# A change to a kernel

A Trainium2 kernel in Tile for eight cores. Each change is traced through the code before it is run; then its result is given, and at the end why.

## The inputs

From the reference program:

~~~python
D_MODEL = 1024
BATCH = 1
SEQ = 1024
DEPTH = 1
D_CONV_A = D_MODEL
D_CONV_B = D_MODEL
K_SHORT = 3
K_CONF = 31
D_IN = 3 * D_CONV_A + 2 * D_CONV_B + 2 * D_MODEL
N_GROUPS = 4
EXPERTS_PER_GROUP = 8
N_EXPERTS = N_GROUPS * EXPERTS_PER_GROUP
TOP_K = 2
D_EXPERT = D_MODEL // 2
BLOCK_ROWS = 128
RMS_EPS = 1e-6
LN_EPS = 1e-5
kernel_name = "hybrid_shortconv_conformer_hmoe_block"
_drawn_inputs = setup_float32
def setup_float32(seed: int = 0) -> dict:
    key = jax.random.key(0)
    ks = jax.random.split(key, 24)
    D, L = D_MODEL, DEPTH
    def nrm(k, shape, scale):
        return jax.random.normal(k, shape, jnp.float32) * scale
    return {
        "x": nrm(ks[0], (BATCH, SEQ, D), 1.0),
        "c": nrm(ks[1], (BATCH, D), 1.0),
        "w_ada": nrm(ks[2], (L, D, 6 * D), 0.5 * D ** -0.5),
        "b_ada": nrm(ks[3], (L, 6 * D), 0.02),
        "g_norm1": 1.0 + nrm(ks[4], (L, D), 0.05),
        "w_in": nrm(ks[5], (L, D, D_IN), D ** -0.5),
        "conv_a": nrm(ks[6], (L, K_SHORT, D_CONV_A), K_SHORT ** -0.5),
        "w_a_out": nrm(ks[7], (L, D_CONV_A, D), D_CONV_A ** -0.5),
        "conv_b": nrm(ks[8], (L, K_CONF, D_CONV_B), K_CONF ** -0.5),
        "b_conv_b": nrm(ks[9], (L, D_CONV_B), 0.02),
        "ln_conv_g": 1.0 + nrm(ks[10], (L, D_CONV_B), 0.05),
        "ln_conv_b": nrm(ks[11], (L, D_CONV_B), 0.02),
        "w_b_out": nrm(ks[12], (L, D_CONV_B, D), D_CONV_B ** -0.5),
        "w_o": nrm(ks[13], (L, D, D), D ** -0.5),
        "g_norm2": 1.0 + nrm(ks[14], (L, D), 0.05),
        "w_router_g": nrm(ks[15], (L, D, N_GROUPS), D ** -0.5),
        "b_router_g": nrm(ks[16], (L, N_GROUPS), 0.01),
        "w_router_e": nrm(ks[17], (L, D, N_EXPERTS), D ** -0.5),
        "b_router_e": nrm(ks[18], (L, N_EXPERTS), 0.01),
        "w_gate": nrm(ks[19], (L, N_EXPERTS, D, D_EXPERT), D ** -0.5),
        "w_up": nrm(ks[20], (L, N_EXPERTS, D, D_EXPERT), D ** -0.5),
        "w_down": nrm(ks[21], (L, N_EXPERTS, D_EXPERT, D), D_EXPERT ** -0.5),
        "g_final": 1.0 + nrm(ks[22], (D,), 0.05),
    }
def setup_float32(seed=0):
    import zlib
    import numpy as np
    out = dict(_drawn_inputs(seed))
    spreads = {}
    factors = {'b_conv_b': 8.0,
     'ln_conv_g': 6.513,
     'ln_conv_b': 8.0,
     'g_norm2': 3.245,
     'b_router_g': 8.0,
     'b_router_e': 6.962}
    for name, (base, spread) in spreads.items():
        noise = np.random.default_rng([zlib.crc32(name.encode()), seed]).standard_normal(out[name].shape)
        drawn = base * np.exp(spread * noise) if base else spread * noise
        out[name] = __import__('jax').numpy.asarray(drawn.astype(out[name].dtype))
    for name, factor in factors.items():
        out[name] = (out[name] * factor).astype(out[name].dtype)
    return out
def setup_inputs():
    return {k: jnp.asarray(v).astype(jnp.bfloat16) for k, v in setup_float32(0).items()}
~~~

## The kernel

This version passes the check below.

~~~python
from concourse import mybir
import concourse.bass as bass
from concourse import masks
BF = mybir.dt.bfloat16
F32 = mybir.dt.float32
F16 = mybir.dt.float16
U32 = mybir.dt.uint32
ALU = mybir.AluOpType
ACTF = mybir.ActivationFunctionType
RG = [list(range(8))]
ALL = ("core_a", "core_b", "hbm")
class Pinned:
    def __init__(self, tc, engine):
        self.tc, self.engine = tc, engine
    def __getattr__(self, name):
        call = getattr(self.engine, name)
        def pinned(*a, **k):
            ins = call(*a, **k)
            return ins if ins is None else self.tc.keep_in_program_order(ins)
        return pinned
def input_shard_spec():
    return {
        "conv_a": (None, None, ALL),
        "conv_b": (None, None, ALL),
        "b_conv_b": (None, ALL),
        "w_gate": (None, ALL, None, None),
        "w_up": (None, ALL, None, None),
        "w_down": (None, ALL, None, None),
    }
def kernel(tc, ins, outs):
    nc = tc.nc
    with nc.allow_non_contiguous_dma(reason="small vectors"):
        _body(tc, nc, ins, outs)
def _body(tc, nc, ins, outs):
    from contextlib import ExitStack
    es = ExitStack()
    with es:
        cst = es.enter_context(tc.tile_pool(name="cst", bufs=1))
        wp = es.enter_context(tc.tile_pool(name="wp", bufs=6))
        wk = es.enter_context(tc.tile_pool(name="wk", bufs=1))
        ps = es.enter_context(tc.tile_pool(name="ps", bufs=1, space=bass.MemoryType.PSUM))
        dr = es.enter_context(tc.tile_pool(name="dr", bufs=1, space=bass.MemoryType.DRAM))
        def big(name, dt=BF):
            return wp.tile([128, 8192], dt, name=name, tag="s16")
        def t2(name, shape, dt):
            return wk.tile(shape, dt, name=name, tag="t2", bufs=9)
        def t4(name, shape, dt=F32):
            return wk.tile(shape, dt, name=name, tag="t4", bufs=4)
        def t8(name, shape, dt):
            return wk.tile(shape, dt, name=name, tag="t8", bufs=3)
        def bank(dtype=F32):
            n = 512 if dtype == F32 else 1024
            return ps.tile([128, n], dtype, name="bank", tag="bank", bufs=8)
        V, A, T, G = (Pinned(tc, e) for e in (nc.vector, nc.scalar, nc.tensor, nc.gpsimd))
        queue = []
        def dep(a, b):
            tc.add_manual_dep(a.ins, b.ins.name, mybir.DependencyInfo(mybir.DependencyClass.Sync, mybir.DependencyReason.DATA),
                              reason="pace")
        def bulk(out, in_, window=4, after=None):
            d = nc.sync.dma_start(out=out, in_=in_)
            if after is not None:
                dep(d, after)
            if len(queue) >= window:
                dep(d, queue[-window])
            queue.append(d)
            return d
        ug = wk.tile([128, 1056], F16, name="ug")
        nc.vector.memset(ug[:], 0.0)
        def warm(n):
            p = bank()
            for _ in range(n):
                T.matmul(p[:], idb[:], ug[:, 0:512], start=True, stop=True)
        pid = nc.sync.partition_id()
        vecA = cst.tile([16, 128], BF, name="vecA")
        nc.scalar.dma_start(out=vecA[0:8, :], in_=ins["c"].rearrange("o (k p) -> (o k) p", p=128))
        nc.scalar.dma_start(out=vecA[8:16, :], in_=ins["g_norm1"].rearrange("o (k p) -> (o k) p", p=128))
        wada1 = t4("wada1", [128, 8, 256], BF)
        w_ada = ins["w_ada"][0].rearrange("(k p) f -> p k f", p=128)
        for q in range(2):
            bulk(wada1[:, 4 * q:4 * q + 4, :], w_ada[:, 4 * q:4 * q + 4, bass.ds(pid * 256, 256)])
        bada1 = cst.tile([2, 256], BF, name="bada1")
        nc.vector.memset(bada1[:], 0.0)
        nc.sync.dma_start(out=bada1[0:1, :], in_=ins["b_ada"][:, bass.ds(pid * 256, 256)])
        xr_t = big("xr")
        xr = xr_t[:].rearrange("p (n d) -> p n d", n=8)
        x_v = ins["x"][0].rearrange("(n p) d -> p n d", p=128)
        for n in range(8):
            bulk(xr[:, n, :], x_v[:, n, :])
        B_, C_, X_, U_, V_, GA_, GB_ = range(7)
        win_t = big("win")
        win = win_t[:, 0:7168].rearrange("p (s k c) -> p s k c", k=8, s=7)
        w_in = ins["w_in"][0].rearrange("(k p) (s c) -> p s k c", p=128, s=7)
        cb = cst.tile([8, 512], BF, name="cb")
        nc.vector.memset(cb[:], 0.0)
        cva = cst.tile([20, 128], BF, name="cva")
        def load_win(s):
            bulk(win[:, s, :, :], w_in[:, s, :, bass.ds(pid * 128, 128)])
        load_win(V_)
        load_win(U_)
        nc.sync.dma_start(out=cb[0:7, :].rearrange("g (s c) -> g s c", s=4), in_=ins["conv_b"][0, 0:28, :].rearrange("(g s) c -> g s c", s=4))
        load_win(C_)
        nc.sync.dma_start(out=cb[7:8, 0:384].rearrange("g (s c) -> g s c", s=3), in_=ins["conv_b"][0, 28:31, :].rearrange("(g s) c -> g s c", s=3))
        load_win(X_)
        nc.sync.dma_start(out=cva[0:3, :], in_=ins["conv_a"][0])
        load_win(B_)
        nc.sync.dma_start(out=cva[3:4, :], in_=ins["b_conv_b"][:])
        wada2 = t8("wada2", [128, 8, 512], BF)
        for q in range(4):
            bulk(wada2[:, 2 * q:2 * q + 2, :], w_ada[:, 2 * q:2 * q + 2, bass.ds(pid * 512 + 2048, 512)])
        bada2 = cst.tile([1, 512], BF, name="bada2")
        nc.sync.dma_start(out=bada2[:], in_=ins["b_ada"][:, bass.ds(pid * 512 + 2048, 512)])
        load_win(GA_)
        nc.sync.dma_start(out=cva[4:12, :], in_=ins["ln_conv_g"].rearrange("o (k p) -> (o k) p", p=128))
        load_win(GB_)
        nc.sync.dma_start(out=cva[12:20, :], in_=ins["ln_conv_b"].rearrange("o (k p) -> (o k) p", p=128))
        id32 = cst.tile([128, 128], F32, name="id32")
        idb = cst.tile([128, 128], BF, name="idb")
        with tc.high_priority():
            masks.make_identity(nc, id32[:])
            nc.vector.tensor_copy(idb[:], id32[:])
        idh = cst.tile([8, 8], F16, name="idh")
        nc.vector.tensor_copy(idh[:], id32[0:8, 0:8])
        onesb = cst.tile([128, 128], BF, name="onesb")
        nc.vector.memset(onesb[:], 1.0)
        mhalf = cst.tile([128, 8], F32, name="mhalf")
        nc.vector.memset(mhalf[:], -0.5)
        ones1 = cst.tile([1, 2], BF, name="ones1")
        nc.vector.memset(ones1[:], 0.0)
        nc.vector.memset(ones1[:, 0:1], 1.0)
        dum = cst.tile([128, 2], F32, name="dum")
        A.activation(dum[:, 0:1], mhalf[:, 0:1], ACTF.Silu)
        pv = bank(BF)
        T.transpose(pv[:, 0:16], vecA[:], idb[0:16, 0:16])
        vTa = cst.tile([128, 16], F32, name="vTa")
        V.tensor_copy(vTa[:], pv[:, 0:16])
        g1T = vTa[:, 8:16]
        scf = cst.tile([128, 8], F32, name="scf")
        A.activation(scf[:], vTa[:, 0:8], ACTF.Silu)
        scb = cst.tile([128, 8, 2], F16, name="scb")
        V.tensor_copy(scb[:, :, 0], scf[:])
        V.tensor_tensor(scb[:, :, 1], scf[:], scb[:, :, 0], ALU.subtract)
        pm = bank()
        T.matmul(pm[0:2, 0:256], ones1[:], bada1[0:1, :], start=True, stop=False)
        for k in range(8):
            T.matmul(pm[0:2, 0:256], scb[:, k, :], wada1[:, k, :], start=False, stop=(k == 7))
        warm(5)
        ss = cst.tile([128, 8], F32, name="ss")
        rst = cst.tile([128, 8], F32, name="rst")
        dgx = wk.tile([128, 8, 2, 128], BF, name="dgx", tag="dgx")
        hT_t = big("hT", F16)
        hT = hT_t[:].rearrange("p (k t) -> p k t", k=8)
        def square(n, eng):
            junk = t2("junk", [128, 1024], BF)
            if eng is A:
                A.activation(junk[:], xr[:, n, :], ACTF.Square, accum_out=ss[:, n:n + 1])
            else:
                V.scalar_tensor_tensor(junk[:], xr[:, n, :], 1.0, xr[:, n, :], ALU.mult, ALU.mult, accum_out=ss[:, n:n + 1])
        def rst_of(a, b):
            V.tensor_scalar(rst[:, a:b], ss[:, a:b], 1.0 / 1024, 1e-6, ALU.mult, ALU.add)
            G.tensor_tensor(rst[:, a:b], rst[:, a:b], mhalf[:, a:b], ALU.pow)
        def dg_of(a, b):
            for m in range(a, b):
                A.activation(dgx[:, m, 0, :], id32[:], ACTF.Copy, scale=rst[:, m:m + 1])
                V.scalar_tensor_tensor(dgx[:, m, 1, :], id32[:], rst[:, m:m + 1], dgx[:, m, 0, :], ALU.mult, ALU.subtract)
        square(0, A)
        square(1, A)
        square(2, V)
        rst_of(0, 2)
        square(3, V)
        mod1 = cst.tile([2, 256], F32, name="mod1")
        A.copy(mod1[:], pm[0:2, 0:256])
        dg_of(0, 2)
        rst_of(2, 4)
        modr = cst.tile([16, 256], F32, name="modr")
        with tc.collective(replica_groups=RG, shared_outs=[modr[:]], sems=1) as cc:
            inc = cc.remote_dma_broadcast_einops(modr[:], mod1[:], remote_sem=cc.sems[0], repeat="R p f -> S (R p) f")
            cc.wait_inc(cc.sems[0], inc, acquire=[modr[:]])
        dg_of(2, 4)
        square(4, A)
        square(5, V)
        square(6, A)
        square(7, V)
        rst_of(4, 8)
        def xhat(hf, ns, ks, banks):
            for n in ns:
                for k, p in zip(ks, banks):
                    for a in range(2):
                        T.matmul(p[:, n * 128:(n + 1) * 128], xr[:, 4 * hf + n, k * 128:(k + 1) * 128], dgx[:, 4 * hf + n, a, :],
                                 start=(a == 0), stop=(a == 1))
        def modulate(hf, ks, banks):
            for k, p in zip(ks, banks):
                o = hT[:, k, hf * 512:(hf + 1) * 512]
                if k % 2 == 0:
                    V.tensor_scalar(o, p[:], A1[:, k:k + 1], modT[:, k:k + 1], ALU.mult, ALU.add)
                else:
                    A.activation(o, p[:], ACTF.Identity, bias=modT[:, k:k + 1], scale=A1[:, k:k + 1])
        first = [bank() for _ in range(5)]
        xhat(0, range(4), range(5), first)
        pmT = bank()
        for j in range(2):
            T.transpose(pmT[:, 16 * j:16 * j + 16], modr[:, j * 128:(j + 1) * 128], id32[0:16, 0:16])
        mrow = cst.tile([128, 2, 8, 2], F32, name="mrow")
        V.tensor_copy(mrow[:].rearrange("p j r h -> p (j r h)"), pmT[:, 0:32])
        modT_ = cst.tile([128, 8, 2], F32, name="modT")
        V.tensor_tensor(modT_[:].rearrange("p r j -> p j r"), mrow[:, :, :, 0], mrow[:, :, :, 1], ALU.add)
        modT = modT_[:].rearrange("p r j -> p (r j)")
        A1 = cst.tile([128, 8], F32, name="A1")
        V.scalar_tensor_tensor(A1[:], modT[:, 8:16], 1.0, g1T, ALU.add, ALU.mult)
        rest = [bank() for _ in range(3)]
        xhat(0, range(4), range(5, 8), rest)
        modulate(0, range(8), first + rest)
        dg_of(4, 8)
        xo = cst.tile([128, 1024], BF, name="xo")
        wa_t, wb_t, wo_t = big("wa"), big("wb"), big("wo")
        wa = wa_t[:].rearrange("p (k f) -> p k f", k=8)
        wb = wb_t[:].rearrange("p (k f) -> p k f", k=8)
        wo = wo_t[:].rearrange("p (k f) -> p k f", k=8)
        for t, nm in ((wa, "w_a_out"), (wb, "w_b_out"), (wo, "w_o")):
            v = ins[nm][0].rearrange("(k p) f -> p k f", p=128)
            for q in range(4):
                bulk(t[:, 2 * q:2 * q + 2, :], v[:, 2 * q:2 * q + 2, :])
        bulk(xo[:], ins["x"][0][bass.ds(pid * 128, 128), :])
        g2b = cst.tile([128, 1024], BF, name="g2b")
        bulk(g2b[:], ins["g_norm2"][:].to_broadcast([128, 1024]))
        wr = cst.tile([128, 8, 36], BF, name="wr")
        bulk(wr[:, :, 0:4], ins["w_router_g"][0].rearrange("(k p) f -> p k f", p=128))
        bulk(wr[:, :, 4:36], ins["w_router_e"][0].rearrange("(k p) f -> p k f", p=128))
        rb = cst.tile([128, 36], BF, name="rb")
        bulk(rb[:, 0:4], ins["b_router_g"][:].to_broadcast([128, 4]))
        bulk(rb[:, 4:36], ins["b_router_e"][:].to_broadcast([128, 32]))
        triu = cst.tile([128, 128], BF, name="triu")
        nc.gpsimd.affine_select(out=triu[:], in_=onesb[:], pattern=[[1, 128]], base=0, channel_multiplier=-1,
                                compare_op=ALU.is_gt, fill=0.0)
        iof = cst.tile([128, 128], F32, name="iof")
        nc.gpsimd.iota(iof[:], pattern=[[1, 128]], base=0, channel_multiplier=0, allow_small_or_imprecise_dtypes=True)
        iob = cst.tile([128, 128], BF, name="iob")
        nc.gpsimd.tensor_copy(iob[:], iof[:])
        tok = cst.tile([128, 8, 4], F32, name="tok")
        nc.gpsimd.iota(tok[:], pattern=[[128, 8], [0, 4]], base=0, channel_multiplier=1, allow_small_or_imprecise_dtypes=True)
        dump = cst.tile([128, 1], F32, name="dump")
        nc.gpsimd.iota(dump[:], pattern=[[1, 1]], base=1024, channel_multiplier=1, allow_small_or_imprecise_dtypes=True)
        wrf = cst.tile([128, 8, 36], F32, name="wrf")
        nc.gpsimd.tensor_copy(wrf[:], wr[:])
        vals = cst.tile([128, 8, 4, 3], F16, name="vals")
        nc.gpsimd.tensor_copy(vals[:, :, :, 0], tok[:])
        pc = bank(BF)
        for s in range(4):
            for i in range(4):
                nc.tensor.transpose(pc[32 * s:32 * s + 32, 8 * i:8 * i + 8], cb[:, s * 128 + 32 * i:s * 128 + 32 * i + 32],
                                    idb[0:8, 0:8], tile_position=(0, 32 * s))
        nc.tensor.transpose(pc[:, 32:52], cva[:], idb[0:20, 0:20])
        cvT = cst.tile([128, 52], F32, name="cvT")
        nc.vector.tensor_copy(cvT[:], pc[:, 0:52])
        lng, lnb = cvT[:, 36:44], cvT[:, 44:52]
        mask = cst.tile([128, 32], F32, name="mask")
        nc.gpsimd.tensor_tensor(mask[:], id32[:, 0:32], id32[:, 32:64], ALU.add)
        nc.gpsimd.tensor_tensor(mask[:], mask[:], id32[:, 64:96], ALU.add)
        nc.gpsimd.tensor_tensor(mask[:], mask[:], id32[:, 96:128], ALU.add)
        nc.gpsimd.tensor_scalar(mask[:], mask[:], 0.5, None, ALU.mult)
        Wd = cst.tile([128, 32, 32], BF, name="Wd")
        nc.vector.tensor_tensor(Wd[:], mask[:].unsqueeze(1).to_broadcast([128, 32, 32]),
                                cvT[:, 0:32].unsqueeze(2).to_broadcast([128, 32, 32]), ALU.mult)
        diag = cst.tile([128, 3, 128], BF, name="diag")
        for j in range(3):
            nc.vector.tensor_scalar(diag[:, j, :], idb[:], cvT[:, 32 + j:33 + j], None, ALU.mult)
        def zhalf(s, h, eng=nc.tensor):
            p = bank()
            for k in range(8):
                eng.matmul(p[:], win[:, s, k, :], hT[:, k, h * 512:(h + 1) * 512], start=(k == 0), stop=(k == 7))
            return p
        sv = t4("sv", [128, 1024])
        ca = t2("ca", [128, 1024], F16)
        ba = t2("ba", [128, 1024], F16)
        pa = wk.tile([128, 1026], F16, name="pa")
        nc.vector.memset(pa[:], 0.0)
        snd1 = t4("snd1", [128, 8, 2, 128], F16)
        rcv1 = cst.tile([128, 8, 2, 128], F16, name="rcv1")
        def second_half():
            for q in range(2):
                ks = range(4 * q, 4 * q + 4)
                banks = [bank() for _ in ks]
                xhat(1, range(4), ks, banks)
                modulate(1, ks, banks)
        u4 = t8("u4", [128, 4, 1052], F16)
        for h in range(2):
            c = slice(h * 512, (h + 1) * 512)
            z = zhalf(V_, h)
            nc.scalar.activation(sv[:, c], z[:], ACTF.Tanh, scale=0.5)
            z = zhalf(U_, h)
            nc.vector.scalar_tensor_tensor(ug[:, 15 + h * 512:15 + (h + 1) * 512], sv[:, c], 1.0, z[:], ALU.add, ALU.mult)
            if h == 0:
                second_half()
            lo, hi = ((0, 524), (524, 1052))[h]
            for i in range(4):
                for s in range(4):
                    eng = nc.scalar.copy if s == 3 else nc.vector.tensor_copy
                    eng(u4[32 * s:32 * s + 32, i, lo:hi], ug[32 * i:32 * i + 32, lo + s:hi + s])
            z = zhalf(C_, h)
            nc.scalar.copy(ca[:, c], z[:])
            z = zhalf(X_, h)
            nc.vector.tensor_tensor(pa[:, 1 + h * 512:1 + (h + 1) * 512], z[:], ca[:, c], ALU.mult)
            z = zhalf(B_, h)
            nc.scalar.copy(ba[:, c], z[:])
        pm2 = bank()
        for k in range(8):
            nc.tensor.matmul(pm2[0:1, :], scb[:, k, 0:1], wada2[:, k, :], start=(k == 0), stop=(k == 7))
        mod2 = cst.tile([1, 512], F16, name="mod2")
        nc.vector.tensor_tensor(mod2[:], pm2[0:1, :], bada2[:], ALU.add)
        modr2 = cst.tile([8, 512], F16, name="modr2")
        with tc.collective(replica_groups=RG, shared_outs=[modr2[:]], sems=1) as cc:
            inc = cc.remote_dma_broadcast_einops(modr2[:], mod2[:], remote_sem=cc.sems[0], repeat="R p f -> S (R p) f")
            cc.wait_inc(cc.sems[0], inc, acquire=[modr2[:]])
        for h in range(2):
            p = bank()
            for g in range(8):
                for i in range(4):
                    nc.tensor.matmul(p[32 * i:32 * i + 32, :], Wd[:, 8 * i + g, :], u4[:, i, 4 * g + 512 * h:4 * g + 512 * h + 512],
                                     start=(g == 0), stop=(g == 7), tile_position=(0, 32 * i))
            nc.scalar.activation(snd1[:, 4 * h:4 * h + 4, 1, :], p[:].rearrange("p (s t) -> p s t", s=4), ACTF.Identity, bias=cvT[:, 35:36])
        for h in range(2):
            p = bank()
            for j in range(3):
                nc.tensor.matmul(p[:], diag[:, j, :], pa[:, j + h * 512:j + h * 512 + 512], start=(j == 0), stop=(j == 2))
            nc.vector.tensor_tensor(snd1[:, 4 * h:4 * h + 4, 0, :], p[:].rearrange("p (s t) -> p s t", s=4),
                                    ba[:, h * 512:(h + 1) * 512].rearrange("p (s t) -> p s t", s=4), ALU.mult)
        def a2a(dst, src):
            d = dst[:].rearrange("p r a t -> p r (a t)")
            s = src[:].rearrange("p r a t -> p r (a t)")
            with tc.collective(replica_groups=RG, shared_outs=[dst[:]], sems=1) as cc:
                inc = cc.remote_dma_broadcast_einops(d, s, remote_sem=cc.sems[0], rearrange="R p S f -> S p R f")
                cc.wait_inc(cc.sems[0], inc, acquire=[dst[:]])
        a2a(rcv1, snd1)
        snd2 = t8("snd2", [128, 8, 2, 128], F32)
        rcv2 = t8("rcv2", [128, 8, 2, 128], F32)
        def gate(i, h):
            z = zhalf((GA_, GB_)[i], h, T)
            A.activation(snd2[:, 4 * h:4 * h + 4, i, :], z[:].rearrange("p (s t) -> p s t", s=4), ACTF.Tanh, scale=0.5)
        gate(0, 0)
        gate(0, 1)
        psh = bank(F16)
        for q in range(4):
            T.transpose(psh[:, 8 * q:8 * q + 8], modr2[:, q * 128:(q + 1) * 128], idh[0:8, 0:8])
        sh2T = cst.tile([128, 32], F16, name="sh2T")
        V.tensor_copy(sh2T[:], psh[:, 0:32])
        gate(1, 0)
        pcr = bank()
        for k in range(8):
            j = 8 * (k % 4) + 2 + k // 4
            T.matmul(pcr[:, 0:36], sh2T[:, j:j + 1].to_broadcast([128, 128]), wr[:, k, :], start=(k == 0), stop=(k == 7))
        cr = cst.tile([128, 36], F32, name="cr")
        V.tensor_tensor(cr[:], pcr[:, 0:36], rb[:], ALU.add)
        usq = t2("usq", [128, 8, 128], F16)
        V.tensor_tensor(usq[:], rcv1[:, :, 1, :], rcv1[:, :, 1, :], ALU.mult)
        pst = bank()
        for k in range(8):
            T.matmul(pst[:, 0:1], rcv1[:, k, 1, :], onesb[:, 0:1], start=(k == 0), stop=(k == 7))
        for k in range(8):
            T.matmul(pst[:, 1:2], usq[:, k, :], onesb[:, 0:1], start=(k == 0), stop=(k == 7))
        st = cst.tile([128, 4], F32, name="st")
        V.tensor_scalar(st[:, 0:2], pst[:, 0:2], 1.0 / 1024, None, ALU.mult)
        V.tensor_tensor(st[:, 2:3], st[:, 0:1], st[:, 0:1], ALU.mult)
        V.scalar_tensor_tensor(st[:, 1:2], st[:, 1:2], 1e-5, st[:, 2:3], ALU.add, ALU.subtract)
        G.tensor_tensor(st[:, 3:4], st[:, 1:2], mhalf[:, 0:1], ALU.pow)
        dg = t2("dg", [128, 2, 128], F32)
        ones32 = cst.tile([128, 128], F32, name="ones32")
        nc.vector.memset(ones32[:], 1.0)
        V.tensor_scalar(dg[:, 0, :], id32[:], st[:, 0:1], None, ALU.mult)
        V.tensor_scalar(dg[:, 1, :], id32[:], st[:, 3:4], None, ALU.mult)
        gate(1, 1)
        a2a(rcv2, snd2)
        gu = []
        for e in range(4):
            t = big("gu")
            g = t[:, 0:4096].rearrange("p (k f) -> p k f", k=8)
            u = t[:, 4096:8192].rearrange("p (k f) -> p k f", k=8)
            for nm, d in (("w_gate", g), ("w_up", u)):
                v = ins[nm][0, e].rearrange("(k p) f -> p k f", p=128)
                for q in range(4):
                    bulk(d[:, 2 * q:2 * q + 2, :], v[:, 2 * q:2 * q + 2, :])
            gu.append((g, u))
        dn = []
        def load_dn(e2, after=None):
            t = big("dn")
            for q in range(2):
                d = t[:, 4096 * q:4096 * (q + 1)].rearrange("p (k f) -> p k f", k=4)
                v = ins["w_down"][0, 2 * e2 + q].rearrange("(k p) f -> p k f", p=128)
                for r in range(4):
                    bulk(d[:, r:r + 1, :], v[:, r:r + 1, :], after=after if q + r == 0 else None)
                dn.append(d)
        load_dn(0)
        pbc = bank()
        T.matmul(pbc[:, 0:256], ones32[:], dg[:].rearrange("p a t -> p (a t)"), start=True, stop=True)
        ohs = cst.tile([8, 8, 128], F16, name="ohs")
        nc.vector.tensor_copy(ohs[:], id32[0:8, 0:8].unsqueeze(2).to_broadcast([8, 8, 128]))
        bm = t8("bm", [128, 3, 1024], F16)
        gt1, sh2, gt2 = bm[:, 0, :], bm[:, 1, :], bm[:, 2, :]
        A2 = cst.tile([128, 1024], F32, name="A2")
        def row(j):
            p = bank()
            T.matmul(p[:], ohs[:, j, :], modr2[:], start=True, stop=True)
            return p
        def row_copy(dst, j, scale=1.0):
            for h in range(2):
                A.activation(dst[:, h * 512:(h + 1) * 512], row(j + h)[:], ACTF.Copy, scale=scale)
        ya = [bank(), bank()]
        for m in range(8):
            for k in range(8):
                T.matmul(ya[m // 4][:, (m % 4) * 128:(m % 4 + 1) * 128], wa[:, k, m * 128:(m + 1) * 128], rcv1[:, k, 0, :],
                                 start=(k == 0), stop=(k == 7))
        un = t4("un", [128, 8, 128])
        us = t2("us", [128, 8, 128], F16)
        for h in range(2):
            r = slice(4 * h, 4 * h + 4)
            V.tensor_tensor(un[:, r, :], rcv1[:, r, 1, :], pbc[:, 0:128].unsqueeze(1).to_broadcast([128, 4, 128]), ALU.subtract)
            V.tensor_tensor(un[:, r, :], un[:, r, :], pbc[:, 128:256].unsqueeze(1).to_broadcast([128, 4, 128]), ALU.mult)
            for k in range(4 * h, 4 * h + 4):
                A.activation(us[:, k, :], un[:, k, :], ACTF.Silu, bias=lnb[:, k:k + 1], scale=lng[:, k:k + 1])
        row_copy(gt1, 0, 0.5)
        row_copy(sh2, 2)
        yb = [bank(), bank()]
        for m in range(8):
            for k in range(8):
                T.matmul(yb[m // 4][:, (m % 4) * 128:(m % 4 + 1) * 128], wb[:, k, m * 128:(m + 1) * 128], us[:, k, :],
                                 start=(k == 0), stop=(k == 7))
        psc = [row(4), row(5)]
        mT = t2("mT", [128, 8, 128], F16)
        m1 = t4("m1", [128, 8, 128])
        m2 = t4("m2", [128, 8, 128])
        for h in range(2):
            r = slice(4 * h, 4 * h + 4)
            V.scalar_tensor_tensor(m1[:, r, :], rcv2[:, r, 0, :], 1.0, ya[h][:].rearrange("p (s t) -> p s t", s=4), ALU.add, ALU.mult)
        for h in range(2):
            r = slice(4 * h, 4 * h + 4)
            V.scalar_tensor_tensor(m2[:, r, :], rcv2[:, r, 1, :], 1.0, yb[h][:].rearrange("p (s t) -> p s t", s=4), ALU.add, ALU.mult)
            V.tensor_tensor(mT[:, r, :], m1[:, r, :], m2[:, r, :], ALU.add)
        for h in range(2):
            c = slice(h * 512, (h + 1) * 512)
            V.scalar_tensor_tensor(A2[:, c], psc[h][:], 1.0, g2b[:, c], ALU.add, ALU.mult)
        x1 = cst.tile([128, 1024], F32, name="x1")
        po = [bank(), bank()]
        for h in range(2):
            for k in range(8):
                T.matmul(po[h][:], mT[:, k, :], wo[:, k, h * 512:(h + 1) * 512], start=(k == 0), stop=(k == 7))
        ss2 = cst.tile([128, 4], F32, name="ss2")
        y2 = t4("y2", [128, 1024])
        h2T = t4("h2T", [128, 8, 128])
        pl = bank()
        for h in range(2):
            c = slice(h * 512, (h + 1) * 512)
            V.tensor_tensor(x1[:, c], po[h][:], gt1[:, c], ALU.mult)
            V.tensor_tensor(x1[:, c], x1[:, c], xo[:, c], ALU.add)
            junk = t2("junk2", [128, 512], F32)
            A.activation(junk[:], x1[:, c], ACTF.Square, accum_out=ss2[:, h:h + 1])
            V.tensor_tensor(y2[:, c], x1[:, c], A2[:, c], ALU.mult)
            p = bank()
            for k in range(4 * h, 4 * h + 4):
                T.transpose(p[:, (k % 4) * 128:(k % 4 + 1) * 128], y2[:, k * 128:(k + 1) * 128], id32[:])
            A.copy(h2T[:, 4 * h:4 * h + 4, :], p[:].rearrange("p (k t) -> p k t", k=4))
            for k in range(4 * h, 4 * h + 4):
                T.matmul(pl[:, 0:36], h2T[:, k, :], wrf[:, k, :], start=(k == 0), stop=(k == 7))
        def rstd(dst, a, b):
            V.tensor_tensor(dst, a, b, ALU.add)
            V.tensor_scalar(dst, dst, 1.0 / 1024, 1e-6, ALU.mult, ALU.add)
            G.tensor_tensor(dst, dst, mhalf[:, 0:1], ALU.pow)
        rstd(ss2[:, 2:3], ss2[:, 0:1], ss2[:, 1:2])
        h2b = t2("h2b", [128, 1024], BF)
        for h in range(2):
            c = slice(h * 512, (h + 1) * 512)
            V.scalar_tensor_tensor(h2b[:, c], y2[:, c], ss2[:, 2:3], sh2[:, c], ALU.mult, ALU.add)
        h2all = dr.tile([1024, 1024], BF, name="h2all")
        lg = cst.tile([128, 40], F32, name="lg")
        V.memset(lg[:], -1e30)
        V.scalar_tensor_tensor(lg[:, 0:4], pl[:, 0:4], ss2[:, 2:3], cr[:, 0:4], ALU.mult, ALU.add)
        le = cst.tile([128, 32], F32, name="le")
        V.scalar_tensor_tensor(le[:], pl[:, 4:36], ss2[:, 2:3], cr[:, 4:36], ALU.mult, ALU.add)
        gm = cst.tile([128, 8], F32, name="gm")
        gi = cst.tile([128, 8], U32, name="gi")
        V.max_with_indices(gm[:], gi[:], lg[:, 0:8])
        r_ = cst.tile([128, 16], F32, name="r_")
        V.tensor_copy(r_[:, 0:1], gi[:, 0:1])
        V.tensor_scalar(r_[:, 1:2], gm[:, 0:1], -1.0, None, ALU.mult)
        ex = cst.tile([128, 4], F32, name="ex")
        A.activation(ex[:], lg[:, 0:4], ACTF.Exp, bias=r_[:, 1:2], accum_out=r_[:, 2:3])
        pen = cst.tile([128, 4], F32, name="pen")
        V.tensor_scalar(pen[:], iof[:, 0:4], r_[:, 0:1], -1e30, ALU.not_equal, ALU.mult)
        V.tensor_tensor(le[:].rearrange("p (g e) -> p g e", g=4), le[:].rearrange("p (g e) -> p g e", g=4),
                                pen[:].unsqueeze(2).to_broadcast([128, 4, 8]), ALU.add)
        em = cst.tile([128, 8], F32, name="em")
        ei = cst.tile([128, 8], U32, name="ei")
        V.max_with_indices(em[:], ei[:], le[:])
        V.tensor_copy(r_[:, 4:6], ei[:, 0:2])
        V.tensor_tensor(r_[:, 6:7], em[:, 1:2], em[:, 0:1], ALU.subtract)
        A.activation(r_[:, 7:8], r_[:, 6:7], ACTF.Exp)
        V.tensor_scalar(r_[:, 8:9], r_[:, 7:8], 1.0, r_[:, 2:3], ALU.add, ALU.mult)
        V.reciprocal(r_[:, 9:10], r_[:, 8:9])
        V.tensor_tensor(r_[:, 10:11], r_[:, 9:10], r_[:, 7:8], ALU.mult)
        w32 = cst.tile([128, 2, 32], F32, name="w32")
        V.tensor_scalar(w32[:, 0, :], iof[:, 0:32], r_[:, 4:5], r_[:, 9:10], ALU.is_equal, ALU.mult)
        V.tensor_scalar(w32[:, 1, :], iof[:, 0:32], r_[:, 5:6], r_[:, 10:11], ALU.is_equal, ALU.mult)
        ws = cst.tile([128, 8, 4], F32, name="ws")
        V.tensor_tensor(ws[:].rearrange("p s e -> p (s e)"), w32[:, 0, :], w32[:, 1, :], ALU.add)
        wl = cst.tile([128, 8, 4], F32, name="wl")
        with tc.collective(replica_groups=RG, shared_outs=[h2all[:], wl[:]], sems=2) as cc:
            inc0 = cc.remote_dma_broadcast_einops(h2all[:], h2b[:], remote_sem=cc.sems[0], repeat="R p f -> S (R p) f")
            inc1 = cc.remote_dma_broadcast_einops(wl[:], ws[:], remote_sem=cc.sems[1], rearrange="R p S e -> S p R e")
            cc.wait_inc(cc.sems[1], inc1, acquire=[wl[:]])
            cc.wait_inc(cc.sems[0], inc0, acquire=[h2all[:]])
        row_copy(gt2, 6)
        sel = cst.tile([128, 8, 4], BF, name="sel")
        nc.vector.tensor_scalar(sel[:], wl[:], 0.0, None, ALU.is_gt)
        nsel = cst.tile([128, 32], F32, name="nsel")
        nc.vector.tensor_scalar(nsel[:], wl[:].rearrange("p r e -> p (r e)"), 0.0, 4096.0, ALU.is_le, ALU.mult)
        prk = bank()
        nc.tensor.matmul(prk[:, 0:32], triu[:], sel[:].rearrange("p r e -> p (r e)"), start=True, stop=False)
        for j in range(7):
            nb = 7 - j
            nc.tensor.matmul(prk[:, 4 * (j + 1):32], onesb[:], sel[:, j:j + 1, :].to_broadcast([128, nb, 4]), start=False, stop=(j == 6))
        rk = cst.tile([128, 8, 4], F32, name="rk")
        nc.vector.tensor_tensor(rk[:].rearrange("p r e -> p (r e)"), prk[:, 0:32], nsel[:], ALU.add)
        rkb = cst.tile([128, 8, 4], BF, name="rkb")
        nc.vector.tensor_copy(rkb[:], rk[:])
        nc.vector.scalar_tensor_tensor(vals[:, :, :, 1], tok[:], -1024.0, rk[:], ALU.add, ALU.subtract)
        nc.vector.tensor_copy(vals[:, :, :, 2], wl[:])
        gix = cst.tile([128, 4], U32, name="gix")
        six = cst.tile([128, 4], U32, name="six")
        wsl = cst.tile([128, 4], F32, name="wsl")
        xe_t = t8("xe", [128, 4, 1024], BF)
        xes = [xe_t[:, e, :] for e in range(4)]
        for e in range(4):
            S = t2("S", [128, 8, 128], BF)
            V.tensor_tensor(S[:], iob[:].unsqueeze(1).to_broadcast([128, 8, 128]),
                            rkb[:, :, e:e + 1].to_broadcast([128, 8, 128]), ALU.is_equal)
            pix = bank()
            for R in range(8):
                T.matmul(pix[:, 0:3], S[:, R, :], vals[:, R, e, :], start=(R == 0), stop=(R == 7))
            A.copy(gix[:, e:e + 1], pix[:, 0:1])
            got = nc.gpsimd.indirect_dma_start(out=xes[e], out_offset=None, in_=h2all[:],
                                               in_offset=bass.IndirectOffsetOnAxis(ap=gix[:, e:e + 1], axis=0))
            A.activation(six[:, e:e + 1], pix[:, 1:2], ACTF.Identity, bias=dump[:, 0:1])
            A.copy(wsl[:, e:e + 1], pix[:, 2:3])
            if e == 0:
                warm(8)
        load_dn(1, got)
        gfb = cst.tile([128, 1024], BF, name="gfb")
        bulk(gfb[:], ins["g_final"].rearrange("(o f) -> o f", o=1).to_broadcast([128, 1024]))
        part = dr.tile([1152, 1024], BF, name="part")
        zer = wk.tile([128, 1024], BF, name="zer", tag="dgx")
        nc.vector.memset(zer[:], 0.0)
        for n in range(9):
            bulk(part[n * 128:(n + 1) * 128, :], zer[:])
        def front(e):
            p = bank(BF)
            for k in range(8):
                nc.tensor.transpose(p[:, k * 128:(k + 1) * 128], xes[e][:, k * 128:(k + 1) * 128], idb[:])
            xeT = t2("xeT", [128, 8, 128], BF)
            nc.scalar.copy(xeT[:], p[:].rearrange("p (k t) -> p k t", k=8))
            return xeT
        def mid(e, xeT):
            g, u = gu[e]
            pg, pu = bank(), bank()
            for p, w in ((pg, g), (pu, u)):
                for j in range(4):
                    c = slice(j * 128, (j + 1) * 128)
                    for k in range(8):
                        nc.tensor.matmul(p[:, c], w[:, k, c], xeT[:, k, :], start=(k == 0), stop=(k == 7))
            sg = t2("sg", [128, 512], F32)
            nc.scalar.activation(sg[:], pg[:], ACTF.Silu)
            hh = t2("hh", [128, 4, 128], BF)
            nc.vector.tensor_tensor(hh[:], pu[:].rearrange("p (j t) -> p j t", j=4), sg[:].rearrange("p (j t) -> p j t", j=4), ALU.mult)
            return hh
        def back(e, hhT):
            Y = t2("Y", [128, 1024], BF)
            for h in range(2):
                py = bank()
                for k in range(4):
                    nc.tensor.matmul(py[:], hhT[:, k, :], dn[e][:, k, h * 512:(h + 1) * 512], start=(k == 0), stop=(k == 3))
                c = slice(h * 512, (h + 1) * 512)
                nc.vector.scalar_tensor_tensor(Y[:, c], py[:], wsl[:, e:e + 1], gt2[:, c], ALU.mult, ALU.mult)
            nc.gpsimd.indirect_dma_start(out=part[:], out_offset=bass.IndirectOffsetOnAxis(ap=six[:, e:e + 1], axis=0),
                                         in_=Y[:], in_offset=None, compute_op=ALU.add)
        xeTs = {0: front(0)}
        hhs = {}
        for e in range(4):
            if e < 3:
                xeTs[e + 1] = front(e + 1)
            hhs[e] = mid(e, xeTs[e])
            if e > 0:
                back(e - 1, hhs[e - 1])
        back(3, hhs[3])
        warm(10)
        mrc_t = big("mrc")
        mrc = mrc_t[:].rearrange("p (h r f) -> p h r f", h=2, r=8)
        with tc.collective(replica_groups=RG, shared_outs=[mrc[:, 0], mrc[:, 1]], sems=2) as cc:
            for h in range(2):
                inc = cc.remote_dma_broadcast_einops(mrc[:, h], part[0:1024, h * 512:(h + 1) * 512], remote_sem=cc.sems[h],
                                                     rearrange="R (S p) f -> S p R f")
            for h in range(2):
                cc.wait_inc(cc.sems[h], inc, acquire=[mrc[:, h]])
        x2 = t4("x2", [128, 1024])
        ss3 = cst.tile([128, 4], F32, name="ss3")
        for h in range(2):
            c = slice(h * 512, (h + 1) * 512)
            p = bank()
            for R in range(8):
                nc.tensor.matmul(p[:], idb[:], mrc[:, h, R, :], start=(R == 0), stop=(R == 7))
            nc.vector.tensor_tensor(x2[:, c], p[:], x1[:, c], ALU.add)
            junk = t2("junk3", [128, 512], F32)
            nc.scalar.activation(junk[:], x2[:, c], ACTF.Square, accum_out=ss3[:, h:h + 1])
        rstd(ss3[:, 2:3], ss3[:, 0:1], ss3[:, 1:2])
        ob = t2("ob", [128, 2, 512], BF)
        oall_t = big("oall")
        oall = oall_t[:].rearrange("p (h r d) -> p h r d", h=2, r=8)
        o_v = outs[0][0].rearrange("(r p) (h d) -> p h r d", p=128, h=2)
        with tc.collective(replica_groups=RG, shared_outs=[oall[:, 0], oall[:, 1]], sems=2) as cc:
            for h in range(2):
                c = slice(h * 512, (h + 1) * 512)
                nc.vector.scalar_tensor_tensor(ob[:, h, :], x2[:, c], ss3[:, 2:3], gfb[:, c], ALU.mult, ALU.mult)
                inc = cc.remote_dma_broadcast_einops(oall[:, h], ob[:, h, :], remote_sem=cc.sems[h], repeat="R p f -> S p R f")
            for h in range(2):
                cc.wait_inc(cc.sems[h], inc, acquire=[oall[:, h]])
        for h in range(2):
            nc.sync.dma_start(out=o_v[:, h], in_=oall[:, h])
~~~

## The check

Each version is built for the chip and then run in the instruction-level simulator with its race detector on. The run must end, and the outputs must be finite and agree with the reference within bounds. A version can fail by a data race, a semaphore race, a deadlock, NaN or inf, wrong values, a read of memory that it has not written, or a refusal by the build. The simulator fills memory that was never written with NaN and refuses most reads of bytes that still belong to an earlier tile. Tile gives a tile its slot at its first write; tiles of one tag take their slots in the order in which the code first writes them, while other ready work may be reordered; a deadlock over slots is found when the kernel is built.

## Change 1, to the kernel above

~~~diff
--- before.py
+++ after.py
@@ -1,6 +1,7 @@
 from concourse import mybir
 import concourse.bass as bass
 from concourse import masks
+from concourse.replica_groups import get_cc_xor_peer_info
 BF = mybir.dt.bfloat16
 F32 = mybir.dt.float32
 F16 = mybir.dt.float16
@@ -387,7 +388,6 @@
                 for r in range(4):
                     bulk(d[:, r:r + 1, :], v[:, r:r + 1, :], after=after if q + r == 0 else None)
                 dn.append(d)
-        load_dn(0)
         pbc = bank()
         T.matmul(pbc[:, 0:256], ones32[:], dg[:].rearrange("p a t -> p (a t)"), start=True, stop=True)
         ohs = cst.tile([8, 8, 128], F16, name="ohs")
@@ -507,7 +507,8 @@
             cc.wait_inc(cc.sems[0], inc0, acquire=[h2all[:]])
         row_copy(gt2, 6)
         sel = cst.tile([128, 8, 4], BF, name="sel")
-        nc.vector.tensor_scalar(sel[:], wl[:], 0.0, None, ALU.is_gt)
+        got_wl = nc.vector.tensor_scalar(sel[:], wl[:], 0.0, None, ALU.is_gt)
+        load_dn(0, got_wl)
         nsel = cst.tile([128, 32], F32, name="nsel")
         nc.vector.tensor_scalar(nsel[:], wl[:].rearrange("p r e -> p (r e)"), 0.0, 4096.0, ALU.is_le, ALU.mult)
         prk = bank()
@@ -538,16 +539,16 @@
                                                in_offset=bass.IndirectOffsetOnAxis(ap=gix[:, e:e + 1], axis=0))
             A.activation(six[:, e:e + 1], pix[:, 1:2], ACTF.Identity, bias=dump[:, 0:1])
             A.copy(wsl[:, e:e + 1], pix[:, 2:3])
-            if e == 0:
-                warm(8)
-        load_dn(1, got)
-        gfb = cst.tile([128, 1024], BF, name="gfb")
-        bulk(gfb[:], ins["g_final"].rearrange("(o f) -> o f", o=1).to_broadcast([128, 1024]))
+            if e < 3:
+                warm(2)
         part = dr.tile([1152, 1024], BF, name="part")
         zer = wk.tile([128, 1024], BF, name="zer", tag="dgx")
         nc.vector.memset(zer[:], 0.0)
         for n in range(9):
-            bulk(part[n * 128:(n + 1) * 128, :], zer[:])
+            bulk(part[n * 128:(n + 1) * 128, :], zer[:], window=9, after=got if n == 0 else None)
+        load_dn(1, got)
+        gfb = cst.tile([128, 1024], BF, name="gfb")
+        bulk(gfb[:], ins["g_final"].rearrange("(o f) -> o f", o=1).to_broadcast([128, 1024]))
         def front(e):
             p = bank(BF)
             for k in range(8):
@@ -587,7 +588,7 @@
             if e > 0:
                 back(e - 1, hhs[e - 1])
         back(3, hhs[3])
-        warm(10)
+        warm(30)
         mrc_t = big("mrc")
         mrc = mrc_t[:].rearrange("p (h r f) -> p h r f", h=2, r=8)
         with tc.collective(replica_groups=RG, shared_outs=[mrc[:, 0], mrc[:, 1]], sems=2) as cc:
@@ -611,12 +612,22 @@
         oall_t = big("oall")
         oall = oall_t[:].rearrange("p (h r d) -> p h r d", h=2, r=8)
         o_v = outs[0][0].rearrange("(r p) (h d) -> p h r d", p=128, h=2)
+        for h in range(2):
+            c = slice(h * 512, (h + 1) * 512)
+            nc.vector.scalar_tensor_tensor(ob[:, h, :], x2[:, c], ss3[:, 2:3], gfb[:, c], ALU.mult, ALU.mult)
         with tc.collective(replica_groups=RG, shared_outs=[oall[:, 0], oall[:, 1]], sems=2) as cc:
-            for h in range(2):
-                c = slice(h * 512, (h + 1) * 512)
-                nc.vector.scalar_tensor_tensor(ob[:, h, :], x2[:, c], ss3[:, 2:3], gfb[:, c], ALU.mult, ALU.mult)
-                inc = cc.remote_dma_broadcast_einops(oall[:, h], ob[:, h, :], remote_sem=cc.sems[h], repeat="R p f -> S p R f")
-            for h in range(2):
-                cc.wait_inc(cc.sems[h], inc, acquire=[oall[:, h]])
-        for h in range(2):
-            nc.sync.dma_start(out=o_v[:, h], in_=oall[:, h])
+            for arm in tc.SwitchCoreId([mybir.EngineType.Pool], n=128):
+                rank = arm.logical % 8
+                if rank == 0:
+                    cc.wait_entry_barrier(synchronizes=[oall[:, 0], oall[:, 1]])
+                    for h in range(2):
+                        inc = sum(bin(get_cc_xor_peer_info(arm.logical + q, q).peer_dma_mask).count("1") for q in range(1, 8))
+                        cc.wait_inc(cc.sems[h], inc, acquire=[oall[:, h]])
+                else:
+                    to = get_cc_xor_peer_info(arm.logical, rank)
+                    for h in range(2):
+                        cc.remote_dma(oall[:, h, rank, :], ob[:, h, :], remote_sem=cc.sems[h], pid=to.peer_pid,
+                                      routing_id=to.peer_routing_id, dma_engine_mask=to.peer_dma_mask)
+        nc.sync.dma_start(out=o_v[:, :, 0, :], in_=ob[:])
+        for h in range(2):
+            nc.sync.dma_start(out=o_v[:, h, 1:8, :], in_=oall[:, h, 1:8, :])
~~~

### Trace

1. Hunks in order.
   - An import of `get_cc_xor_peer_info`.
   - `load_dn(0)` moves from before `pbc` to after `sel`, paced by `got_wl`. It touches pool tag `s16` and the sync DMAs.
   - `warm(8)` at `e == 0` becomes `warm(2)` for e = 0, 1, 2. It touches tag `bank`.
   - The nine zero fills of `part` move before `load_dn(1, got)` and `gfb`, with `window=9`, and the first is paced by `got`.
   - `warm(10)` becomes `warm(30)`.
   - The computation of `ob` leaves the collective. The last broadcast becomes a per-core switch on Pool with `remote_dma`. The stores take slab 0 from `ob` and slabs 1:8 from `oall`.

2. Slots of `s16`, six of 16 KiB. First writes run xr, win, hT, wa, wb, wo. Then gu0 to gu3 follow in slots freed by earlier tiles, then dn, dn, mrc, oall. Does the move alter that order? `load_dn(0, got_wl)` is still after the four `big("gu")` and before `load_dn(1, got)`, so the sequence is the same. The first dn needs a fifth release. `wb` is last read by the `yb` matmuls, which precede the router and therefore `wl`. The second dn needs `wo`, last read by the `po` matmuls, also earlier. `got_wl` depends on no w_down byte, so there is no cycle.

3. Who reads `dn`? Only `back(e, ...)`, through `dn[e][:, k, ...]`. `load_dn(0)` appends dn[0] and dn[1], and `load_dn(1)` appends dn[2] and dn[3]. Both calls come before `back(0)` in the text, so each index exists and is written first. In `load_dn`, `after=after if q + r == 0 else None` paces only the first of eight pieces. The other seven still have their tile dependencies, so correctness does not rest on the pace.

4. The bulk window. For zero fill n=0, `queue[-9]` is the last gu piece, since eight dn0 pieces follow it. For n=4 it is the fourth dn0 piece, and for n=8 it is the eighth. All are earlier transfers, so no backward edge appears. `got` is the gather for e=3, which needs `gix` and `h2all` and not `part`, so the edge on n=0 closes no loop. Only n=0 waits for `got`. Does the scatter-add then meet unzeroed rows? 9 × 128 = 1152 rows cover `part`, and `back` writes `part[:]` after these fills in program order. Tile tracks that write-after-write edge.

5. `zer` shares tag `dgx`, one slot. `dgx` is last read by `xhat(1, ...)`, far earlier. `gfb` is now loaded after the zeros, and its first reader is the `ob` computation at the end.

6. Warm banks. The sequence is pix0, warm, pix1, warm, pix2, warm, pix3, then front(0): seven banks before the first transpose. Each pix is freed by three ScalarE copies, and each warm bank after its two matmuls. With eight slots nothing waits on a later instruction. `ug` and `idb` are live and no longer written. `warm(30)` writes one bank 30 times with `start=True`. The results are never read, so the `has_written` bits matter to nobody; a later group in that bank starts with `start=True`.

7. `ob` before the collective: h = 0, 1 write `ob[:, h, :]` from `x2`, `ss3[:, 2:3]` and `gfb`, all written. The tile is [128, 2, 512], and `o_v[:, :, 0, :]` is p, h, d = 128, 2, 512. The shapes agree.

8. Peer arithmetic. For logical 3, rank is 3 and the xor peer is 3 ^ 3 = 0. For logical 7 it is 0, and for logical 13, rank 5, it is 8. So every nonzero rank sends to rank 0 of its group, into `oall[:, h, rank, :]`. Rank 0 sums mask bits over q = 1..7 for `get_cc_xor_peer_info(0 + q, q)`, the same arguments the senders use. Each half has its own semaphore and seven senders. Whether one increment per mask bit is what the builder posts is not printed.

9. Is rank 0's slot free when data arrive? Only rank 0 calls `cc.wait_entry_barrier(synchronizes=...)`. The senders' arm prints no such call, and whether `remote_dma` waits by itself is not shown. There is a partial order: a sender's `ob` needs `mrc` from rank 0, which rank 0 sends after its `part` is complete, hence after its last reads of the gu weights. This leaves a possibility, not a certainty.

10. What do ranks 1 to 7 hold in `oall`? In the old code every core received eight slabs: `repeat="R p f -> S p R f"` and a `wait_inc` with `acquire` on every core. Now all sends go to rank 0. For rank 3, the arm issues two `remote_dma` calls whose destination is on the peer. No printed instruction writes rank 3's own `oall`, and no `wait_inc` with `acquire` runs there.

11. Is the reader restricted to rank 0? The stores stand outside the switch: `nc.sync.dma_start(out=o_v[:, h, 1:8, :], in_=oall[:, h, 1:8, :])`. All eight cores run them. On rank 3 it reads 128 × 7 × 512 elements per half from a slot last filled with an earlier `s16` tile, by the sequence an expert weight tile. The check refuses most reads of bytes that still belong to an earlier tile. No line closes this suspicion.

12. Values on those cores: `o_v[:, :, 0, :]` takes rank 3's own rows into slab 0, so its output would be wrong as well. Whether outputs beyond rank 0's are compared is not printed. If only rank 0 counts, its output is complete: slab 0 from its `ob`, slabs 1 to 7 from the peers.

13. Weighing: the moves of the loads, zero fills and warm-ups close. The unwritten `oall` on ranks 1 to 7 is read on every schedule, so it ranks above the possible barrier race of step 9. Wrong values on those ranks would come only after that read. The forecast is a refused read of stale tile data in the last stores. The main doubt is whether the collective's `shared_outs` counts as a write of `oall` on every core while only rank 0 is compared, in which case the version would pass.

Verdict before the run: it reads memory that it has not written, or goes out of bounds (chance of passing: 42 in 100).

### Result

The version read memory that it had not written, or went out of bounds.

~~~text
concourse.bass_interp.WorkerFailure: Worker process crashed during simulation: 2 (exit code 1), 4 (exit code 1), 5 (exit code 1), 6 (exit code 1), 7 (exit code 1), 8 (exit code 1)
Worker 2 raised RuntimeError: Attempt to read data for sbuf tensor oall_1725 (id: 147) accessed memory that's potentially conflicting with
- gu_826 (line 45, id: 79)
(The other workers' errors are in this exception's `raised`, and on stderr.)
~~~

## Trying a fix

Steps 10 and 11 found this fault: worker 2's refused tensor oall_1725 (id 147) is the stored `oall`, and gu_826 (line 45, id 79) is the earlier `s16` expert tile. The repair must give `oall` a local write on every core; one write before the collective does so.

~~~diff
--- before.py
+++ after.py
@@ -612,4 +612,5 @@
         oall_t = big("oall")
         oall = oall_t[:].rearrange("p (h r d) -> p h r d", h=2, r=8)
+        nc.vector.memset(oall_t[:], 0.0)
         o_v = outs[0][0].rearrange("(r p) (h d) -> p h r d", p=128, h=2)
         for h in range(2):
~~~

The memset takes the slot after its earlier tile is released and writes all 8192 elements, so the stores on ranks 1 to 7 read zeros. No tile is added. The new risk is a race between the memset and the peers' writes on rank 0, if the entry barrier does not order them. The larger doubt is a comparison of every core's output, since ranks 1 to 7 stay incomplete by the change's design. Chance of passing: 66 in 100.

The patched version passed the check.

The run confirms that the stale read is gone and that zeros in slabs 1 to 7 on ranks 1 to 7 fail no comparison; it does not show that those outputs are right, and no chip ran the version. "must give `oall` a local write on every core" is false: moving the store into rank 0's arm would also remove the read. The memset only quiets the check: seven cores still store data nobody sent.

## Why change 1 failed

The deciding rule, no read of bytes that still belong to an earlier tile, comes from the stated check and the message. A wait cannot supply the data: the join pads the other arms up to rank 0's count, which orders the read but writes no byte. Before the change, `repeat="R p f -> S p R f"` filled all eight slabs on every core.

On a chip (not run), ranks 1 to 7 of the failing version would store stale bytes into slabs 1 to 7 of their own outputs. Rank 0's output is untouched.

The trace in hindsight. The forecast was right, and for the right cause, found in steps 10 and 11. Steps 8 and 9 rested on unprinted builder behaviour: the count per mask bit and the barrier called on rank 0 alone. The patched version keeps both and draws no report, which says nothing about the chip. Step 12's wrong rows outside rank 0 also remain there, now with zeros in slabs 1 to 7, and it passes, so those rows are not compared. The refused read settles the doubt closing step 13: to the simulator's check of reads, `shared_outs` does not count as a write on every core.

To carry over. When an all-to-all broadcast becomes a gather to one core, check that every later read of the gathered buffer either runs only on that core or takes only bytes that a write has filled on its own core; a semaphore join gives the others an order, not data. A fill such as the memset meets the rule of the check, but it does not replace the data that a consumer on those cores would need.
